# A change to a kernel

A Trainium2 kernel in Tile. Each change is traced through the code before it is run; then its result is given, and at the end why.

## The inputs

From the reference program:

~~~python
D_MODEL = 1024
BATCH = 1
SEQ = 1024
DEPTH = 2
A_HEADS = 4
A_KEY_DIM = 128
A_VAL_DIM = 128
A_KEY_WIDTH = A_HEADS * A_KEY_DIM
A_WIDTH = A_HEADS * A_VAL_DIM
HGRN_CHUNK = 64
B_WIDTH = D_MODEL - A_WIDTH
B_BLOCKS = 8
B_BLOCK_DIM = B_WIDTH // B_BLOCKS
B_CONV = 4
RG_C = 8.0
C_HEADS = 16
C_HEAD_DIM = D_MODEL // C_HEADS
Q_BLOCK = 128
D_FF = 2816
FFN_CONV = 3
EPS = 1e-6
N_EVEN = (DEPTH + 1) // 2
N_ODD = DEPTH // 2
EVEN_SIZES = (A_KEY_WIDTH, A_KEY_WIDTH, A_WIDTH, A_WIDTH, B_WIDTH, B_WIDTH)
EVEN_IN = sum(EVEN_SIZES)
ODD_SIZES = (D_MODEL, D_MODEL, D_MODEL, C_HEADS)
ODD_IN = sum(ODD_SIZES)
kernel_name = 'hybrid_hgrn2_rglru_fox_convffn'
_drawn_inputs = setup_inputs
def setup_inputs(seed: int = 0) -> dict:
    key = jax.random.key(seed)
    ks = jax.random.split(key, 20)
    f32 = jnp.float32
    nrm = jax.random.normal
    a0 = jax.random.uniform(ks[11], (N_EVEN, B_WIDTH), f32, 0.9 ** (1.0 / RG_C), 0.999 ** (1.0 / RG_C))
    return {
        'x': nrm(ks[0], (BATCH, SEQ, D_MODEL), f32),
        'norm_gains': 1.0 + 0.1 * nrm(ks[1], (DEPTH, 4, D_MODEL), f32),
        'even_w_in': nrm(ks[2], (N_EVEN, D_MODEL, EVEN_IN), f32) * D_MODEL ** -0.5,
        'hgrn_lb_logits': 0.1 * nrm(ks[3], (DEPTH + 1, A_KEY_WIDTH), f32),
        'hgrn_norm': 1.0 + 0.1 * nrm(ks[4], (N_EVEN, A_WIDTH), f32),
        'rg_conv_w': nrm(ks[5], (N_EVEN, B_CONV, B_WIDTH), f32) * B_CONV ** -0.5,
        'rg_conv_b': 0.01 * nrm(ks[6], (N_EVEN, B_WIDTH), f32),
        'rg_wa': nrm(ks[7], (N_EVEN, B_BLOCKS, B_BLOCK_DIM, B_BLOCK_DIM), f32) * B_BLOCK_DIM ** -0.5,
        'rg_ba': 0.01 * nrm(ks[8], (N_EVEN, B_WIDTH), f32),
        'rg_wx': nrm(ks[9], (N_EVEN, B_BLOCKS, B_BLOCK_DIM, B_BLOCK_DIM), f32) * B_BLOCK_DIM ** -0.5,
        'rg_bx': 0.01 * nrm(ks[10], (N_EVEN, B_WIDTH), f32),
        'rg_lambda': jnp.log(a0) - jnp.log1p(-a0),
        'even_w_out': nrm(ks[12], (N_EVEN, A_WIDTH + B_WIDTH, D_MODEL), f32) * (A_WIDTH + B_WIDTH) ** -0.5,
        'odd_w_in': nrm(ks[13], (N_ODD, D_MODEL, ODD_IN), f32) * D_MODEL ** -0.5,
        'fox_f_bias': jax.random.uniform(ks[14], (N_ODD, C_HEADS), f32, 1.0, 5.0),
        'odd_w_out': nrm(ks[15], (N_ODD, D_MODEL, D_MODEL), f32) * D_MODEL ** -0.5,
        'ffn_w_up': nrm(ks[16], (DEPTH, D_MODEL, 2 * D_FF), f32) * D_MODEL ** -0.5,
        'ffn_conv_w': nrm(ks[17], (DEPTH, FFN_CONV, 2 * D_FF), f32) * FFN_CONV ** -0.5,
        'ffn_conv_b': 0.01 * nrm(ks[18], (DEPTH, 2 * D_FF), f32),
        'ffn_w_down': nrm(ks[19], (DEPTH, D_FF, D_MODEL), f32) * D_FF ** -0.5,
    }
def setup_inputs(seed=0):
    import zlib
    import numpy as np
    out = dict(_drawn_inputs(seed))
    spreads = {}
    factors = {'hgrn_lb_logits': 8.0, 'rg_ba': 34.946, 'rg_bx': 25.755, 'ffn_conv_b': 4.76}
    for name, (base, spread) in spreads.items():
        noise = np.random.default_rng([zlib.crc32(name.encode()), seed]).standard_normal(out[name].shape)
        drawn = base * np.exp(spread * noise) if base else spread * noise
        out[name] = __import__('jax').numpy.asarray(drawn.astype(out[name].dtype))
    for name, factor in factors.items():
        out[name] = (out[name] * factor).astype(out[name].dtype)
    return out
~~~

## The kernel

This version passes the check below. Parts that the changes do not touch are left out, as marked.

~~~python
from contextlib import ExitStack
import concourse.bass as bass
import concourse.tile as tile
from concourse import mybir
from concourse.masks import make_identity
from concourse._compat import with_exitstack
F32 = mybir.dt.float32
F32R = mybir.dt.float32r
I32 = mybir.dt.int32
BF16 = mybir.dt.bfloat16
U8 = mybir.dt.uint8
AF = mybir.ActivationFunctionType
ALU = mybir.AluOpType
AX = mybir.AxisListType
PSUM = bass.MemoryType.PSUM
DRAM = bass.MemoryType.DRAM
P = 128
D = 1024
T = 1024
KT = D // P
HT = 512
NH = T // HT
DFF = 2816
FT = DFF // P
EPS = 1e-6
NEG = -3.0e38
NSLOT = 23
NHALF = 11
KEY_STEPS, SCORE_STEPS, GATE_STEPS, MIX_STEPS, OUT_STEPS = 26, 8, 14, 20, 20
NORM_STEPS, DOWN_NORM_STEPS, TURN_STEPS = ((36, 46), (36, 30)), (36, 56), 2
AHEAD = 6
HF = FT // 2
PASSES = ((0, 1), (2, 3)), ((0, 1), (2,), (3,))
# ... lines 34 to 54 left out
):
    nc = tc.nc
    act, dve, pe, pool = nc.scalar, nc.vector, nc.tensor, nc.gpsimd
    const = ctx.enter_context(tc.tile_pool(name="const", bufs=1))
    dram = ctx.enter_context(tc.tile_pool(name="dram", bufs=1, space=DRAM))
    small = ctx.enter_context(tc.tile_pool(name="small", bufs=3))
    psp = ctx.enter_context(tc.tile_pool(name="psp", bufs=2, space=PSUM))
    rawp = ctx.enter_context(tc.tile_pool(name="rawp", bufs=3))
    wp = ctx.enter_context(tc.tile_pool(name="wp", bufs=4))
    hpool = ctx.enter_context(tc.tile_pool(name="hpool", bufs=4))
    low = [False]
    pools = {}
    stage = [None]
    def open_stage(**bufs):
        if stage[0] is not None:
            stage[0].close()
        stage[0] = ExitStack()
        pools.clear()
        for name, n in bufs.items():
            pools[name] = stage[0].enter_context(tc.tile_pool(name=name, bufs=n, reuse_waits="tile"))
    def open_rows():
        open_stage(s4=NSLOT, s2=NHALF)
    open_rows()
    def slot(name, shape=(P, D), dt=F32):
        return pools["s4"].tile(list(shape), dt, tag="s4", name=name)
    def half_slot(name, shape=(P, HT), dt=F32):
        return pools["s2"].tile(list(shape), dt, tag="s2", name=name)
    def bank(name):
        return psp.tile([P, HT], F32, tag="b4", name=name, bufs=4)
    def pj():
        return psp.tile([P, HT], F32, tag="pj", name="pj")
    def tr():
        return psp.tile([P, 4, P], F32, tag="tr", name="tr")
    x_rows = [x[0, t * P : (t + 1) * P, :] for t in range(8)]
    out_rows = [out[0, t * P : (t + 1) * P, :] for t in range(8)]
    mids = [
        [dram.tile([P, D], F32, tag=f"mid{i}_{t}", name=f"mid{i}_{t}") for t in range(8)]
        for i in range(3)
    ]
    hidden = [
        {
            nm: [dram.tile([P, n, HT] if n > 1 else [P, HT], F32, tag=f"{nm}_{l}_{f}", name=f"{nm}_{l}_{f}") for f in range(HF)]
# ... lines 97 to 100 left out
    started = [dram.tile([P, 2, HT], F32, tag=f"started{f}", name=f"started{f}") for f in range(AHEAD)]
    ident = const.tile([P, P], F32, name="ident")
    make_identity(nc, ident)
    later = []
    def after(n, fn):
        later.append([n, fn])
    def run_later(force=False):
        for it in later:
            it[0] -= 1
        while later:
            due = [it for it in later if force or it[0] <= 0]
            if not due:
                break
            for it in due:
                later.remove(it)
                it[1]()
    def rsqrt(v, n, tagp):
        y = small.tile([P, n], F32, tag=f"ry{n}", name=f"ry_{tagp}")
        c = small.tile([P, n], F32, tag=f"rc{n}", name=f"rc_{tagp}")
        dve.tensor_scalar(
            out=y.bitcast(I32), in0=v.bitcast(I32), scalar1=-0.5, scalar2=float(0x5F3759DF),
            op0=ALU.mult, op1=ALU.add,
        )
        for _ in range(3):
            dve.tensor_tensor(out=c, in0=y, in1=y, op=ALU.mult)
            dve.scalar_tensor_tensor(out=c, in0=c, scalar=-0.5, in1=v, op0=ALU.mult, op1=ALU.mult)
            dve.scalar_tensor_tensor(out=y, in0=c, scalar=1.5, in1=y, op0=ALU.add, op1=ALU.mult)
        return y
    def log1p_into(o, e, tmp, tmp2):
        dve.tensor_scalar(out=tmp, in0=e, scalar1=2.0, scalar2=None, op0=ALU.add)
        dve.reciprocal(out=tmp, in_=tmp)
        dve.tensor_tensor(out=tmp, in0=tmp, in1=e, op=ALU.mult)
        dve.tensor_tensor(out=tmp2, in0=tmp, in1=tmp, op=ALU.mult)
        dve.tensor_scalar(out=o, in0=tmp2, scalar1=1.0 / 15.0, scalar2=None, op0=ALU.mult)
        for n in (13, 11, 9, 7, 5, 3):
            dve.scalar_tensor_tensor(out=o, in0=o, scalar=1.0 / n, in1=tmp2, op0=ALU.add, op1=ALU.mult)
        dve.scalar_tensor_tensor(out=o, in0=o, scalar=1.0, in1=tmp, op0=ALU.add, op1=ALU.mult)
    def load_split(src, a, alloc=None):
        b = HT // a
        raw = rawp.tile([P, a, b], F32, tag="raw", name="raw")
        nc.sync.dma_start(out=raw, in_=src)
        if alloc is None:
            hl = wp.tile([P, 2, a, b], F32R, tag="hl", name="hl")
        else:
            hl = alloc([P, 2, a, b])
        act.copy(hl[:, 0], raw)
        (pool if low[0] else dve).tensor_tensor(out=hl[:, 1], in0=raw, in1=hl[:, 0].bitcast(F32), op=ALU.subtract)
        return hl
    def split(hi, lo, src):
        act.copy(hi, src)
        dve.tensor_tensor(out=lo, in0=src, in1=hi.bitcast(F32), op=ALU.subtract)
    def mm3(o, wh, wl, xh, xl, start, stop, taps=False):
        pe.matmul(o, wh, xh, start=start, stop=False, skip_group_check=taps)
        pe.matmul(o, wh, xl, start=False, stop=False, skip_group_check=taps)
        pe.matmul(o, wl, xh, start=False, stop=stop, skip_group_check=taps)
    def load_cols(w, alloc=None):
        return [load_split(w[i].rearrange("p (k c) -> p k c", k=4), 4, alloc) for i in range(2)]
    def proj_steps(o, wt, h, half):
        hh, hl = h[half]
        for k in range(KT):
            w = wt[k // 4]
            mm3(o, w[:, 0, k % 4], w[:, 1, k % 4], hh[:, k, :], hl[:, k, :], k == 0, k == KT - 1)
            yield
    def proj_cols(o, wt, h, half):
        for _ in proj_steps(o, wt, h, half):
            run_later()
    def new_half(i):
        return tuple(hpool.tile([P, KT, HT], F32R, tag="hT", name=f"h{s}{i}") for s in "hl")
    def new_h():
        return [new_half(i) for i in range(NH)]
    def rows_cols():
        return [hpool.tile([P, KT, HT], F32, tag="hT", name=f"hb{i}") for i in range(NH)]
    def gain_bcast(l, i):
        gs = []
        for n in range(2):
            g = half_slot(f"gain{l}{i}")
            nc.gpsimd.dma_start(out=g, in_=gains[l, i, n * HT : (n + 1) * HT].partition_broadcast(P))
            gs.append(g)
        return gs
    def root(a, b):
        nv, y, c = (small.tile([P, 1], F32, tag=f"r{t}", name=f"r{t}") for t in "vyc")
        dve.tensor_scalar(out=a, in0=a, scalar1=D * EPS, scalar2=None, op0=ALU.add)
        dve.tensor_scalar(out=nv, in0=b, scalar1=a, scalar2=-0.5 / D, op0=ALU.add, op1=ALU.mult)
        dve.tensor_scalar(
            out=y.bitcast(I32), in0=nv.bitcast(I32), scalar1=-0.5, scalar2=float(0x5F3759DF - 2**30 - 2**22),
            op0=ALU.mult, op1=ALU.add,
        )
        for _ in range(3):
            dve.tensor_scalar(out=c, in0=y, scalar1=y, scalar2=nv, op0=ALU.mult, op1=ALU.mult)
            dve.scalar_tensor_tensor(out=y, in0=c, scalar=1.5, in1=y, op0=ALU.add, op1=ALU.mult)
        return y
    def moments(n, parts):
        if n == 1:
            return root(*parts)
        ss = small.tile([P, n], F32, tag=f"m{n}", name="ss")
        srcs = parts if isinstance(parts, list) else [parts]
        if len(srcs) == 2:
            dve.tensor_tensor(out=ss, in0=srcs[0], in1=srcs[1], op=ALU.add)
            dve.tensor_scalar(out=ss, in0=ss, scalar1=1.0 / D, scalar2=EPS, op0=ALU.mult, op1=ALU.add)
        else:
            dve.tensor_scalar(out=ss, in0=srcs[0], scalar1=1.0 / D, scalar2=EPS, op0=ALU.mult, op1=ALU.add)
        return rsqrt(ss, n, "m")
    def norm_rows(xts, g, spare=None):
        n = len(xts)
        ss = small.tile([P, n], F32, tag=f"ss{n}", name="ss")
        hts = []
        for i in range(n):
            ht = spare[i] if spare else slot("ht")
            act.activation(out=ht, in_=xts[i], func=AF.Square, accum_out=ss[:, i : i + 1])
            hts.append(ht)
        rs = moments(n, ss)
        for i in range(n):
# ... lines 213 to 219 left out
    def turns(ts, hts, h, new=None):
        new = new or tr
        def turn(t, ht, q):
            c0 = (t % 4) * P
            tp = new()
            for k in range(4):
                pe.transpose(tp[:, k, :], ht[:, (4 * q + k) * P : (4 * q + k + 1) * P], ident)
            if not isinstance(h[t // 4], tuple):
                act.copy(h[t // 4][:, 4 * q : 4 * q + 4, c0 : c0 + P], tp)
                return
            hh, hl = h[t // 4]
            split(hh[:, 4 * q : 4 * q + 4, c0 : c0 + P], hl[:, 4 * q : 4 * q + 4, c0 : c0 + P], tp)
        return [lambda t=t, ht=ht, q=q: turn(t, ht, q) for t, ht in zip(ts, hts) for q in range(2)]
    def turn_later(ts, hts, h, n, new=None, gap=TURN_STEPS):
        for i, fn in enumerate(turns(ts, hts, h, new)):
            after(n + gap * i, fn)
    def pre_norm(ts, xts, g, h):
        hts = norm_rows(xts, g)
        turn_later(ts, hts, h, NORM_STEPS[ts[0] // 4][ts[0] // 2 % 2], gap=1 if ts[0] == 6 else TURN_STEPS)
    def tok_proj(half, tiles, wsrc, xsrc, gpost, dst, tail, early, passes=((0, 1, 2, 3),), beside=None, part=None, kept={}, primed=None):
        nk = len(tiles)
        ss0 = small.tile([P, 4], F32, tag="ss0", name="ss0")
        ss1 = small.tile([P, 4], F32, tag="ss1", name="ss1")
        def product(nh, acc, ks):
            for k in ks:
                w = kept[k] if nh and k in kept else load_split(wsrc(k, nh), 1)
                if beside and nh == 0:
                    beside(k)
                at = tiles[k]
                for tt, o in acc.items():
                    ah = at[:, 0, tt * P : (tt + 1) * P]
                    al = at[:, 1, tt * P : (tt + 1) * P]
                    mm3(o, ah, al, w[:, 0, 0], w[:, 1, 0], k == ks[0], k == ks[-1])
                    run_later()
        acc = {tt: bank("dn") for tt in range(4)}
        product(0, acc, range(nk))
        y0, y1 = {}, {}
        for tt in range(4):
# ... lines 258 to 260 left out
        def squares(tts):
            for tt in tts:
                y1[tt] = slot("y1")
                if part:
                    dve.tensor_tensor(out=y1[tt][:, :HT], in0=acc[tt], in1=part[tt], op=ALU.add)
                    acc[tt] = y1[tt][:, :HT]
                junk = half_slot("junk") if len(tts) == 1 else y1[tt][:, HT:]
                act.activation(out=junk, in_=acc[tt], func=AF.Square, accum_out=ss1[:, tt : tt + 1])
        def gains(tts):
            for tt in tts:
                dve.tensor_tensor(out=y1[tt][:, HT:], in0=acc[tt], in1=gpost[1], op=ALU.mult)
        def load_res(tt):
            xt = slot("xt")
            nc.sync.dma_start(out=xt, in_=xsrc[4 * half + tt])
            return xt
        res, rest = {}, []
        for ps in passes:
            if part:
                acc = dict(enumerate([pj(), pj()] + [tr().rearrange("p a b -> p (a b)") for _ in range(2)]))
                product(1, acc, [nk - 1])
            else:
                acc = {tt: bank("dn") for tt in ps}
                product(1, acc, sorted(range(nk), key=lambda k: (k + 0.5 if k < len(kept) else (k - len(kept) + 0.7) * nk / (nk - len(kept)))))
            if early:
                squares(ps)
                if primed and ps == passes[-1]:
                    primed()
                if primed:
                    res = {tt: load_res(tt) for tt in ps}
                gains(ps)
            for n in range(0, len(ps), 2):
                tts = ps[n : n + 2]
                xts, spare = [], []
                last = len(tts) == 1
                if not early:
                    squares(tts)
                if last:
                    gains(tts)
                cols = slice(tts[0], tts[-1] + 1)
                rs = moments(len(tts), [ss0[:, cols], ss1[:, cols]])
                if not early and not last:
                    gains(tts)
                for i, tt in enumerate(tts):
                    xt = res.pop(tt) if tt in res else load_res(tt)
                    y, r = y1[tt], rs[:, i : i + 1]
# ... lines 306 to 312 left out
                    else:
                        nc.sync.dma_start(out=dst[4 * half + tt], in_=y)
                    xts.append(y)
                    spare.append(xt)
                rest.append(tail([4 * half + tt for tt in tts], xts, spare))
        for fn in rest:
            if fn:
                fn()
    def tail_to(hn, g):
        return lambda ts, xts, _: pre_norm(ts, xts, g, hn)
    def combined(raws, begun):
        a11, a12, a21, a22 = raws
        def split_of(src, eng):
            w = wp.tile([P, 2, 4, P], F32R, tag="hl", name="hl")
            act.copy(w[:, 0], src)
            eng.tensor_tensor(out=w[:, 1], in0=src, in1=w[:, 0].bitcast(F32), op=ALU.subtract)
            return w
        def mixed(eng, a, b, op):
            t = pools["ws"].tile([P, 4, P], F32, tag="ws", name="ws")
            eng.tensor_tensor(out=t, in0=a, in1=b, op=op)
            return t
        s1 = mixed(pool, a21, a22, ALU.add)
        if begun:
            s2 = mixed(dve, s1, a11, ALU.subtract)
            yield split_of(s2, dve)
            yield split_of(s1, dve)
            yield split_of(mixed(pool, a11, a21, ALU.subtract), dve)
            yield split_of(mixed(dve, a12, s2, ALU.subtract), dve)
            yield split_of(a22, dve)
            return
        yield split_of(a11, pool)
        yield split_of(s1, dve)
        s2 = mixed(dve, s1, a11, ALU.subtract)
        yield split_of(s2, dve)
        yield split_of(mixed(dve, a12, s2, ALU.subtract), dve)
        yield split_of(mixed(pool, a11, a21, ALU.subtract), dve)
        yield split_of(a12, pool)
        yield split_of(a22, dve)
    def up(l, hb, load_first, begin_down):
        cw = cws[l]
        def operand(own):
            shape = [P, 2, 4, HT]
            if own:
                return pools["ops"].tile(shape, F32R, tag="ops", name="op")
            return hpool.tile(shape, F32R, tag="hT", name="op")
        def split_k(b, k, src, eng=dve):
            act.copy(b[:, 0, k : k + 2], src)
            eng.tensor_tensor(out=b[:, 1, k : k + 2], in0=src, in1=b[:, 0, k : k + 2].bitcast(F32), op=ALU.subtract)
        def raw(f, s, i):
            own = s == 0 and "uraw" in pools
            name = "uraw" if own else "raw"
            t = (pools["uraw"] if own else rawp).tile([P, 4, P], F32, tag=name, name=name)
            nc.sync.dma_start(out=t, in_=w_up[l, s * FT + f, i].rearrange("p (k c) -> p k c", k=4))
            return t
        def tap(name="tap"):
            return pools["tap"].tile([P, HT], F32, tag="tap", name=name)
        def room(name):
            tag = "cc" if name == "c" else "cy"
            return pools[tag].tile([P, T], F32, tag=tag, name=name)
        def product(o, a, b, start):
            for k in range(4):
                mm3(o, a[:, 0, k], a[:, 1, k], b[:, 0, k], b[:, 1, k], start and k == 0, k == 3, True)
                run_later()
        def conv(s, f, c):
            ch = s * FT + f
            y = room("y")
            act.activation(out=y, in_=c, func=AF.Identity, scale=cw[:, 2, ch : ch + 1], bias=cw[:, 3, ch : ch + 1])
            for d in (1, 2):
                dve.scalar_tensor_tensor(
                    out=y[:, d:], in0=c[:, : T - d], scalar=cw[:, 2 - d, ch : ch + 1], in1=y[:, d:],
                    op0=ALU.mult, op1=ALU.add,
                )
            return y
        b11, b21 = operand(False), operand(False)
        for i, b in enumerate((b11, b21)):
            for k in (0, 2):
                split_k(b, k, hb[0][:, 4 * i + k : 4 * i + k + 2])
        first = [slice(0, HT), slice(HT, T)]
        order = [f + i * HF for f in range(HF) for i in range(2)]
        for n in range(0, AHEAD, 2):
            ws = [[], []]
            for i in range(2):
                for e, f in enumerate(order[n : n + 2]):
                    a = raw(f, 0, i)
                    w = wp.tile([P, 2, 4, P], F32R, tag="hl", name="hl")
                    act.copy(w[:, 0], a)
                    dve.tensor_tensor(out=w[:, 1], in0=a, in1=w[:, 0].bitcast(F32), op=ALU.subtract)
                    ws[e].append(w)
            xs = []
            for e in range(2):
                y, x, p1 = pj(), bank("x"), half_slot("p1")
                product(y, ws[e][0], b11, True)
                act.copy(x, y)
                act.copy(p1, y)
                nc.sync.dma_start(out=started[n + e][:, 0], in_=p1)
                xs.append(x)
            for e in range(2):
                c1 = half_slot("c1")
                product(xs[e], ws[e][1], b21, False)
                act.copy(c1, xs[e])
                nc.sync.dma_start(out=started[n + e][:, 1], in_=c1)
        run_later(True)
        open_stage(uraw=5, ws=4, cc=3, ops=4, cy=3, tap=4)
        def factors(n):
            f = order[n]
            return combined([raw(f, s, i) for s in range(2) for i in range(2)], n < AHEAD)
        ws = factors(0)
        early = [next(ws) for _ in range(2)]
        t2, t1, b22 = (operand(True) for _ in range(3))
        room2 = pools["ops"].tile([P, 2, 4, HT], F32, tag="ops", name="m")
        (h11, h21), (h12, h22) = ([[h[:, 4 * i + k : 4 * i + k + 2] for k in (0, 2)] for i in range(2)] for h in hb)
        for n in range(2):
            dve.tensor_tensor(out=h11[n], in0=h12[n], in1=h11[n], op=ALU.subtract)
            m = room2[:, 0, 2 * n : 2 * n + 2]
            dve.tensor_tensor(out=m, in0=h22[n], in1=h11[n], op=ALU.subtract)
            split_k(t2, 2 * n, m)
            dve.tensor_tensor(out=h21[n], in0=h21[n], in1=m, op=ALU.subtract)
        t3, t4 = operand(True), operand(False)
        def rest():
            for b, src in ((t1, h11), (t3, h12), (b22, h22), (t4, h21)):
                for n in range(2):
                    if b is t3:
                        dve.tensor_tensor(out=h12[n], in0=h22[n], in1=h12[n], op=ALU.subtract)
                    split_k(b, 2 * n, src[n])
                yield
        others = rest()
        next(others)
        def sums(n, g0, gt, c):
            f, d, s = order[n], hidden[l], c[:, first[0]]
            if f < HF:
                nc.sync.dma_start(out=d["a11"][f], in_=gt[:, first[0]])
                dve.tensor_tensor(out=s, in0=gt[:, first[0]], in1=gt[:, first[1]], op=ALU.subtract)
                nc.sync.dma_start(out=d["s3"][f], in_=s)
                return
            f -= HF
            nc.sync.dma_start(out=d["a2"][f], in_=gt.rearrange("p (h c) -> p h c", h=2))
            dve.tensor_tensor(out=g0[:, first[1]], in0=g0[:, first[1]], in1=gt[:, first[1]], op=ALU.add)
            dve.tensor_tensor(out=g0[:, first[0]], in0=g0[:, first[1]], in1=g0[:, first[0]], op=ALU.subtract)
            nc.sync.dma_start(out=d["s21"][f], in_=g0.rearrange("p (h c) -> p h c", h=2))
            dve.tensor_tensor(out=s, in0=gt[:, first[0]], in1=g0[:, first[0]], op=ALU.subtract)
            nc.sync.dma_start(out=d["s4"][f], in_=s)
        def begin(n):
            p1, c1 = tap("p1"), room("c")
            nc.sync.dma_start(out=p1, in_=started[n][:, 0])
            nc.sync.dma_start(out=c1[:, first[0]], in_=started[n][:, 1])
            return p1, c1
        g0 = None
        for n, f in enumerate(order):
            if n == FT - 4:
                load_first()
            more = factors(n + 1) if n + 1 < FT else begin_down()
            take, nxt = iter(early), []
            def ahead():
                nxt.append(next(more))
            y, z = pj(), bank("z")
            u2, q, c2 = tap("u2"), tap("q"), room("c")
            def second():
                dve.tensor_tensor(out=c2[:, first[1]], in0=y, in1=q, op=ALU.add)
            def third():
                dve.tensor_tensor(out=c1[:, first[1]], in0=z, in1=u2, op=ALU.add)
            if n < AHEAD:
                p1, c1 = begin(n)
                act.copy(y, p1)
                w = next(ws)
                product(y, next(take), t2, False)
                act.copy(u2, y)
                w2 = next(ws)
                product(z, next(take), t1, True)
                act.copy(q, z)
                w3 = next(ws)
                next(others, None)
                product(y, w, t3, False)
                second()
                ahead()
                next(others, None)
                product(z, w2, b22, False)
                third()
                ahead()
                next(others, None)
            else:
                c1, x, w3 = room("c"), bank("x"), None
                product(y, next(take), b11, True)
                act.copy(x, y)
                w = next(ws)
                product(z, next(take), t1, True)
                act.copy(q, z)
                w2 = next(ws)
                product(y, next(take), t2, False)
                act.copy(u2, y)
                w3 = next(ws)
                product(z, w, b22, False)
                third()
                w4 = next(ws)
                product(y, w2, t3, False)
                second()
                ahead()
                product(x, w3, b21, False)
                w3 = w4
                act.copy(c1[:, first[0]], x)
                ahead()
            gt = conv(0, f, c1)
            act.activation(out=gt, in_=gt, func=AF.Gelu_apprx_tanh)
            product(y, w3, t4, False)
            act.copy(c2[:, first[0]], y)
            if n + 1 >= AHEAD:
                ahead()
            vl = conv(1, f, c2)
            dve.tensor_tensor(out=gt, in0=gt, in1=vl, op=ALU.mult)
            sums(n, g0, gt, c1)
            g0, ws, early = gt, more, nxt
        open_rows()
    def down(l, xsrc, dst, tail, primed):
# ... lines 525 to 527 left out
        passes = PASSES[last]
        held, tens, kept, t2 = [None] * 4, {}, {}, {}
        made, st = [], {}
        def hold(b):
            held[b] = [hpool.tile([P, 8, HT], F32, tag="hT", name="wd"), None]
        def rest_of(b):
            held[b][1] = slot("we", (P, 2, HT))
            if b // 2 not in tens:
                tens[b // 2] = slot("wf", (P, 2, HT))
        def block(b, k):
            if k < 8:
                return held[b][0][:, k]
            return held[b][1][:, k - 8] if k < 10 else tens[b // 2][:, b % 2]
        def load_row(b, k):
            r0 = (b % 2 * HF + k) * P
            nc.sync.dma_start(out=block(b, k), in_=w_down[l, r0 : r0 + P, b // 2 * HT : (b // 2 + 1) * HT])
        b11, b21, b12, b22 = (lambda k, b=b: block(b, k) for b in range(4))
        rows = [(0, k) for k in (8, 9, 10)] + [(1, k) for k in (8, 9, 10)] + [(b, k) for b in (2, 3) for k in range(HF)]
        def less(out, a, b):
            dve.tensor_tensor(out=out, in0=a, in1=b, op=ALU.subtract)
        def make_t2(k):
            t2[k] = half_slot("t2")
            less(t2[k], b22(k), b11(k))
        def make_t4(k):
            dve.tensor_tensor(out=b21(k), in0=b21(k), in1=b11(k), op=ALU.add)
        products = [
            (lambda k: d["a11"][k], b11, None),
            (lambda k: d["a2"][k][:, 0], b21, lambda k: less(b11(k), b12(k), b11(k))),
            (lambda k: d["s21"][k][:, 0], lambda k: t2[k], make_t2),
            (lambda k: d["s21"][k][:, 1], b11, lambda k: less(b21(k), b21(k), b22(k))),
            (lambda k: d["s4"][k], b22, lambda k: less(b12(k), b22(k), b12(k))),
            (lambda k: d["s3"][k], b12, make_t4),
        ]
        steps = [(n, k, range(4)) for n in range(6) for k in range(HF)]
        steps += [(6 + p, k, tts) for p, tts in enumerate(passes) for k in range(HF)]
        raws = {}
        def fetch(i):
            n, k, tts = steps[i]
            cs = slice(tts[0] * P, (tts[-1] + 1) * P)
            src = products[n][0](k) if n < 6 else d["a2"][k][:, 1, cs]
            if i < 4:
                r = pools["uraw"].tile([P, 4, P], F32, tag="uraw", name="ar").rearrange("p a b -> p (a b)")
            elif i % 2 or i < 8:
                r = rawp.tile([P, HT], F32, tag="raw", name="ar")
# ... lines 572 to 574 left out
            nc.sync.dma_start(out=r, in_=src)
            raws[i] = r
        def keep(k):
            if k < 4 or last:
                if k % 4 == 0:
                    st["keep"] = hpool.tile([P, 4, 2, HT], F32R, tag="hT", name="kept")
                return st["keep"][:, k % 4]
            return slot("kept", (P, 2, HT), F32R) if k < 8 else None
        def make():
            i = len(made)
            if i == len(steps):
                return
            n, k, tts = steps[i]
            if i >= 4:
                for _ in range(2):
                    if rows:
                        b, kk = rows.pop(0)
                        if held[b] is None:
                            hold(b)
                        if kk >= 8 and held[b][1] is None:
                            rest_of(b)
                        load_row(b, kk)
                while st["fetched"] < min(i + 6, len(steps)):
                    fetch(st["fetched"])
                    st["fetched"] += 1
            if n < 6 and products[n][2]:
                products[n][2](k)
            r = raws.pop(i)
            a = st["ring"][:, i] if i < 4 else st["al"][i % 4]
            w_ = r.shape[-1]
            split(a[:, 0, :w_], a[:, 1, :w_], r)
            if n > 6 and k in kept:
                w = kept[k]
            else:
# ... lines 609 to 611 left out
                else:
                    w = wp.tile([P, 2, HT], F32R, tag="hl", name="hl")
                src = products[n][1](k) if n < 6 else b21(k)
                split(w[:, 0], w[:, 1], src)
            made.append((a, w))
        def early():
            st["ring"] = hpool.tile([P, 4, 2, HT], F32R, tag="hT", name="ring")
            for i in range(7):
                fetch(i)
            st["fetched"] = 7
            hold(1)
            for k in range(8):
                load_row(1, k)
            for _ in range(4):
                make()
                yield
        def load_first():
            hold(0)
            for k in range(8):
                load_row(0, k)
        def run():
# ... lines 633 to 635 left out
            sums = [[small.tile([P, 4], F32, tag=f"sq{h}{n}", name=f"sq{h}{n}", bufs=1) for n in range(2)] for h in range(2)]
            done = [0]
            def product(accs, start):
                n, _, tts = steps[done[0]]
                for k in range(HF):
                    a, w = made[done[0]]
                    done[0] += 1
                    while len(made) < min(done[0] + 3, len(steps)):
                        make()
                    for j, i in enumerate(tts):
                        cs = slice(j * P, (j + 1) * P)
                        mm3(accs[i], a[:, 0, cs], a[:, 1, cs], w[:, 0], w[:, 1], start and k == 0, k == HF - 1, True)
                        run_later()
            def square(h, n, i, src):
                act.activation(out=half_slot("junk"), in_=src, func=AF.Square, accum_out=sums[h][n][:, i : i + 1])
            def add(i, cs, o):
                dve.tensor_tensor(out=ys[i][:, cs], in0=o, in1=ys[i][:, cs], op=ALU.add)
            ya = [pj(), pj()] + [tr().rearrange("p a b -> p (a b)") for _ in range(2)]
            product(ya, True)
            for i in range(4):
                act.copy(ys[i][:, lo], ya[i])
            x = [bank("x") for _ in range(4)]
            product(x, True)
            for i in range(4):
                add(i, lo, x[i])
                square(0, 0, i, ys[i][:, lo])
            product(ya, False)
            for i in range(4):
                act.copy(ys[i][:, hi], ya[i])
            z = [bank("z") for _ in range(4)]
            product(z, True)
            for i in range(4):
                act.copy(ys[4 + i][:, hi], z[i])
            product(z, False)
            for i in range(4):
                add(i, hi, z[i])
                square(0, 1, i, ys[i][:, hi])
            def finish(h, tts):
                cols = slice(tts[0], tts[-1] + 1)
                rs = moments(len(tts), [sums[h][n][:, cols] for n in range(2)])
                xts, spare = [], []
                for i, tt in enumerate(tts):
                    xt = slot("xt")
                    nc.sync.dma_start(out=xt, in_=xsrc[4 * h + tt])
                    y, r = ys[4 * h + tt], rs[:, i : i + 1]
                    for n, cs in enumerate((lo, hi)):
                        dve.scalar_tensor_tensor(
                            out=y[:, cs], in0=y[:, cs], scalar=r, in1=gpost[n], op0=ALU.mult, op1=ALU.mult
# ... lines 684 to 709 left out
    def ffn(l, hb, xsrc, dst, tail, primed=None):
        load_first, early, run = down(l, xsrc, dst, tail, primed)
        up(l, hb, load_first, early)
        run()
    fgc = const.tile([P, 3, 4], F32, name="fgc")
    hvec = const.tile([P, 16], F32, name="hvec")
    vec = const.tile([P, 48], F32, name="vec")
    gcol = const.tile([P, KT], F32, name="gcol")
    sph = const.tile([P, 4], F32, name="sph")
    spn = const.tile([P, 4], F32, name="spn")
    cws = [const.tile([P, 4, 2 * FT], F32, name=f"cw{l}") for l in range(2)]
    ones = const.tile([P, P], F32, name="ones")
    fb = const.tile([16, 1], F32, name="fb")
    rh = const.tile([P, 4, 3], F32, name="rh")
    mask = const.tile([P, 4, P], U8, name="mask")
    cmask = const.tile([P, P], U8, name="cmask")
    negs = const.tile([P, P], F32, name="negs")
# ... lines 727 to 729 left out
    def mixer_vectors():
        lbv = vec[:, 0:12].rearrange("p (r h) -> p r h", r=3)
        mx = small.tile([P, 4], F32, tag="mx", name="mx", bufs=1)
        dve.tensor_tensor(out=mx, in0=lbv[:, 0], in1=lbv[:, 1], op=ALU.max)
        dve.tensor_tensor(out=mx, in0=mx, in1=lbv[:, 2], op=ALU.max)
        ex = small.tile([P, 3, 4], F32, tag="ex", name="ex", bufs=1)
# ... lines 736 to 746 left out
    def decay_vectors():
        lam = vec[:, 44:48]
        e = small.tile([P, 4], F32, tag="se", name="se", bufs=1)
        a1 = small.tile([P, 4], F32, tag="sa", name="sa", bufs=1)
        a2 = small.tile([P, 4], F32, tag="sb", name="sb", bufs=1)
        dve.scalar_tensor_tensor(out=e, in0=lam, scalar=-1.0, in1=lam, op0=ALU.mult, op1=ALU.min)
        act.activation(out=e, in_=e, func=AF.Exp)
        log1p_into(sph, e, a1, a2)
        dve.tensor_scalar(out=a1, in0=lam, scalar1=-1.0, scalar2=0.0, op0=ALU.mult, op1=ALU.max)
        dve.scalar_tensor_tensor(out=sph, in0=sph, scalar=2.0, in1=a1, op0=ALU.mult, op1=ALU.add)
        dve.tensor_scalar(out=sph, in0=sph, scalar1=4.0, scalar2=None, op0=ALU.mult)
        dve.tensor_scalar(out=spn, in0=sph, scalar1=-1.0, scalar2=None, op0=ALU.mult)
# ... lines 759 to 777 left out
    def value(hd, half, i):
        return vals[half][i // 2][:, i % 2, hd * P : (hd + 1) * P]
    def hgrn_blocks(hd):
        tiles = {}
        c0, c1, n1 = (fgc[:, i, hd : hd + 1] for i in range(3))
        prev = [None]
        def both(nm):
            if nm not in tiles:
                tiles[nm] = slot(nm, (P, NH, HT))
            return tiles[nm]
        def forget(half, o):
            fg = both("fg")[:, half]
            scaled(fg, o, half)
            act.activation(out=fg, in_=fg, func=AF.Tanh, scale=0.5)
            if half:
                decays()
# ... lines 794 to 808 left out
            def turn(half):
                kT = tr()
                for i in range(4):
                    pe.transpose(kT[:, i, :], both("kh")[:, half, i * P : (i + 1) * P], ident)
                act.copy(both("kt")[:, half], kT.rearrange("p a b -> p (a b)"))
            for half in range(NH):
                after(KEY_STEPS + 2 * half, lambda half=half: turn(half))
        def query(half, o):
            q, y = both("q")[:, half], half_slot("s")
            scaled(y, o, half)
            act.activation(out=q, in_=y, func=AF.Tanh, scale=0.5)
            dve.scalar_tensor_tensor(out=q, in0=q, scalar=1.0, in1=y, op0=ALU.add, op1=ALU.mult)
            dve.scalar_tensor_tensor(out=q, in0=q, scalar=0.5, in1=both("fg")[:, half], op0=ALU.mult, op1=ALU.mult)
        def gate(half, o):
            sg = both("sg")[:, half]
            scaled(sg, o, half)
            act.activation(out=sg, in_=sg, func=AF.Tanh, scale=0.5)
            after(SCORE_STEPS, lambda: scores(half))
# ... lines 827 to 858 left out
        def combine(half, states):
# ... lines 860 to 874 left out
            ss = small.tile([P, 4], F32, tag="ss4", name="ss4")
# ... lines 876 to 895 left out
    def rg_x(c):
        cc = slice(c, c + 1)
        bdw = const.tile([P, 2, P], F32, tag="bdw", name="bdw")
        nc.gpsimd.dma_start(out=bdw, in_=w_gates[c].rearrange("p (a b) -> p a b", a=2))
        xfs, gas, gxs, ws = (slot(n, (P, NH, HT)) for n in ("xf", "ga", "gx", "w"))
        def conv(half, o):
            xf, y = xfs[:, half], half_slot("s")
            scaled(y, o, half)
            o = y
            act.activation(out=xf, in_=o, func=AF.Identity, scale=cvw[:, 3, cc], bias=cvb[:, cc])
            for d in (1, 2, 3):
                wcol = cvw[:, 3 - d, cc]
                dve.scalar_tensor_tensor(
                    out=xf[:, d:], in0=o[:, : HT - d], scalar=wcol, in1=xf[:, d:], op0=ALU.mult, op1=ALU.add
                )
                if half:
                    dve.scalar_tensor_tensor(
                        out=xf[:, :d], in0=rh[:, c, 3 - d :], scalar=wcol, in1=xf[:, :d],
                        op0=ALU.mult, op1=ALU.add,
                    )
            if not half:
                dve.tensor_copy(rh[:, c, :], o[:, HT - 3 :])
            after(GATE_STEPS, lambda: gates(half))
# ... lines 919 to 936 left out
    def rg_y(c):
        def gelu(half, o):
            gy = half_slot("s")
            scaled(gy, o, half)
            act.activation(out=gy, in_=gy, func=AF.Gelu_apprx_tanh)
            def finish():
                dve.tensor_tensor(out=gy, in0=gy, in1=hs[c][:, half], op=ALU.mult)
                m = mix[4 + c][half] = slot("mix", (P, 2, HT), F32R)
                split(m[:, 0], m[:, 1], gy)
            after(MIX_STEPS, finish)
        return [(20 + c, gelu)]
    def block(evac, halves, wt, new=pj):
        for half in halves:
            o = new()
            for _ in proj_steps(o, wt, h, half):
                run_later()
            evac(half, o)
    rb = slot("rb", (P, NH, HT))
    def scaled(y, o, half):
        dve.tensor_tensor(out=y, in0=o, in1=rb[:, half], op=ALU.mult)
# ... lines 957 to 970 left out
    def root_squares(half, acc):
# ... lines 972 to 974 left out
        ss = small.tile([P, 4], F32, tag="rx", name="rx")
# ... lines 976 to 981 left out
        def spread():
            o = tr().rearrange("p a b -> p (a b)")
            pe.matmul(o, ones, acc, start=True, stop=True)
            act.copy(rb[:, half], o)
# ... lines 986 to 995 left out
        ws = []
# ... lines 997 to 1041 left out
    od = [[dram.tile([P, HT], F32, tag=f"od{j}_{i}", name=f"od{j}_{i}") for i in range(NH)] for j in range(8)]
    qa = dram.tile([16, 4, T], F32, tag="qa", name="qa")
    ka = dram.tile([16, 4, T], F32, tag="ka", name="ka")
    zd = dram.tile([16, T], F32, tag="zd", name="zd")
    gs = {}
    def gate_setup():
# ... lines 1048 to 1053 left out
        wr = rawp.tile([P, KT, 16], F32, tag="raw", name="wfr")
# ... lines 1055 to 1071 left out
    def gate_logits(half):
        wf = gs["wf"]
        o = pj()
        hh, hl = h3[half]
        for k in range(KT):
            pe.matmul(o, wf[:, k, :], hh[:, k, :], start=(k == 0), stop=False)
            pe.matmul(o, wf[:, k, :], hl[:, k, :], start=False, stop=(k == KT - 1))
        zt = half_slot("zt", (16, HT))
        act.copy(zt, o[32:48, :])
        dve.scalar_tensor_tensor(out=zt, in0=o[0:16, :], scalar=fb, in1=zt, op0=ALU.add, op1=ALU.add)
        nc.sync.dma_start(out=zd[:, half * HT : (half + 1) * HT], in_=zt)
    def gate_sums():
        z, e, s1, s2, ls = gs["seg"][:5]
        nc.sync.dma_start(out=z, in_=zd.rearrange("h (s c) -> (h s) c", c=P))
        dve.scalar_tensor_tensor(out=e, in0=z, scalar=-1.0, in1=z, op0=ALU.mult, op1=ALU.min)
        act.activation(out=e, in_=e, func=AF.Exp)
        log1p_into(ls, e, s1, s2)
        dve.tensor_scalar(out=z, in0=z, scalar1=0.0, scalar2=None, op0=ALU.min)
        dve.scalar_tensor_tensor(out=ls, in0=ls, scalar=-2.0, in1=z, op0=ALU.mult, op1=ALU.add)
        dve.tensor_tensor_scan(s1, ones, ls, 0.0, ALU.mult, ALU.add)
    def gate_rows():
        s1, pfx, c, crs = gs["seg"][2], gs["seg"][6], gs["seg"][7], gs["crs"]
        off = pj()
        pe.matmul(off[:, 0:2], pfx, s1[:, P - 2 : P], start=True, stop=True)
        offs = small.tile([P, 1], F32, tag="offs", name="offs", bufs=1)
# ... lines 1097 to 1111 left out
    bufs = {}
    def qkv_slots(par, nm):
        if (par, nm) not in bufs:
            if nm == "v":
                bufs[par, nm] = [slot("v", (P, 8, P), F32R) for _ in range(2)]
            else:
                bufs[par, nm] = [[slot(f"{nm}{n}", (P, T), F32R) for _ in range(2)] for n in range(2)]
        return bufs[par, nm]
    MINE = [slice(0, 64), slice(64, 128)]
    def evac_q(j, half, o):
        cs = slice(half * HT, (half + 1) * HT)
        q1, q2 = proj[j]["q"]
        for i in range(2):
            mine, oth = MINE[i], MINE[1 - i]
            act.mul(q1[i][mine, cs], o[mine, :], 0.125)
            nc.sync.dma_start(out=q1[i][oth, cs].bitcast(F32), in_=q1[i][mine, cs].bitcast(F32))
            dve.scalar_tensor_tensor(
                out=q2[i][0:64, cs], in0=o[mine, :], scalar=0.125,
                in1=q1[i][mine, cs].bitcast(F32), op0=ALU.mult, op1=ALU.subtract,
            )
    def evac_k(j, half, o):
        cs = slice(half * HT, (half + 1) * HT)
        k1, k2 = proj[j]["k"]
        for i in range(2):
            mine, oth = MINE[i], MINE[1 - i]
            act.copy(k1[i][mine, cs], o[mine, :])
            nc.sync.dma_start(out=k2[i][0:64, cs].bitcast(F32), in_=k1[i][mine, cs].bitcast(F32))
            dve.tensor_tensor(
                out=k1[i][oth, cs], in0=o[mine, :], in1=k1[i][mine, cs].bitcast(F32), op=ALU.subtract
            )
# ... lines 1142 to 1145 left out
        def finish():
            t = tr() if j == 7 else pj().rearrange("p (a b) -> p a b", b=P)
            for i in range(4):
                pe.transpose(t[:, i, :], vT[:, i * P : (i + 1) * P], ident)
            kb = slice(4 * half, 4 * half + 4)
            for i in range(2):
                mine, oth = MINE[i], MINE[1 - i]
                split(vs[i][:, kb, mine], vs[i][:, kb, oth], t[:, :, mine])
            if half:
                proj[j]["ready"] = True
        after(4, finish)
    EVAC = {"q": evac_q, "k": evac_k, "v": evac_v}
    COL = {"q": 0, "k": 8, "v": 16}
    def project(j, order):
        pr = proj[j] = {"ready": False, "scores": False}
        ws = {}
        def fetch(nm):
            alloc = None
            if j == 0 and nm == "v":
                alloc = lambda shape: slot("w0", shape, F32R)
            ws[nm] = load_cols(w_qkv[COL[nm] + j], alloc)
            pr[nm] = qkv_slots(j % 2, nm)
# ... lines 1168 to 1183 left out
    def aug(j):
        for nm, src in (("q", qa), ("k", ka)):
            for i in range(2):
                nc.sync.dma_start(out=proj[j][nm][1][i][64:68, :].bitcast(F32), in_=src[2 * j + i])
    GORD = [(0, 0), (1, 3), (0, 1), (1, 2), (1, 1), (0, 2), (1, 0), (0, 3)]
    GLAST = [(0, 0), (1, 1), (1, 0), (0, 1), (1, 3), (0, 2), (1, 2), (0, 3)]
    LOOK, LOOKLAST = 3, 6
    def attention():
# ... lines 1192 to 1199 left out
        nxt, cnt = 10**9, 0
# ... lines 1201 to 1209 left out
        def score(gi, b, c0):
# ... lines 1211 to 1216 left out
            if c0 == 0:
                st["nm"] = small.tile([P, 2], F32, tag="nm", name="nm", bufs=6)
                st["sm"] = small.tile([P, 2], F32, tag="sm", name="sm", bufs=6)
# ... lines 1220 to 1287 left out
        at = 0
# ... lines 1289 to 1302 left out
    EARLY = 2
    def load_mix(half, j):
        m = ms[half][j] = slot("m1", (P, 2, HT), F32R)
        oj = rawp.tile([P, HT], F32, tag="raw", name="oj")
        nc.sync.dma_start(out=oj, in_=od[j][half])
        act.copy(m[:, 0], oj)
        pool.tensor_tensor(out=m[:, 1], in0=oj, in1=m[:, 0].bitcast(F32), op=ALU.subtract)
    def out1(k, nh):
        return w_out1[k * P : (k + 1) * P, nh * HT : (nh + 1) * HT].unsqueeze(1)
# ... lines 1312 to 1314 left out
        def fetch():
            t0, k = turns[len(ready)]
            if t0 == 0:
                load_mix(0, k)
            ready.append(load_split(out1(k, 1), 1))
        for _ in range(EARLY):
# ... lines 1321 to 1336 left out
    def fill():
        for j in range(1, 8):
            yield from project(j, [(nm, half) for nm in "qkv" for half in range(NH)])
        for _ in early_out():
            run_later()
            yield
    filler = fill()
    done = [0]
    def more(n=1):
        for _ in range(n):
            if next(filler, 0) == 0:
                return False
            done[0] += 1
        return True
# ... lines 1351 to 1379 left out
    for _ in first:
# ... lines 1381 to 1419 left out
_INS = [
# ... lines 1421 to 1423 left out
_OUTS = [((1, 1024, 1024), "float32")]
# ... lines 1425 to 1429 left out
    def blocks(w):
        lead, n = w.shape[:-2], w.shape[-1]
        w = w.reshape(*lead, 2, 4, P, n // P, P)
        d = len(lead)
        return w.transpose(*range(d), d + 3, d, d + 2, d + 1, d + 4).reshape(*lead, n // P, 2, P, 4 * P)
# ... lines 1435 to 1462 left out
def kernel(**inputs):
# ... lines 1464 to 1471 left out
    for name in _INS:
        a = _np.ascontiguousarray(laid[name])
        arrays[f"in_{name}_dram"] = a
        args.append(nc.dram_tensor(f"in_{name}_dram", a.shape, _mybir.dt.from_np(a.dtype), kind="ExternalInput").ap())
    for i, (shape, dtype) in enumerate(_OUTS):
        dt = _mybir.dt.from_np(_np.dtype(dtype))
        args.append(nc.dram_tensor(f"out_{i}_dram", shape, dt, kind="ExternalOutput").ap())
# ... lines 1479 to 1484 left out
~~~

## The check

Each version is built for the chip and then run in the instruction-level simulator with its race detector on. The run must end, and the outputs must be finite and agree with the reference within bounds. A version can fail by a data race, a semaphore race, a deadlock, NaN or inf, wrong values, a read of memory that it has not written, or a refusal by the build. The simulator fills memory that was never written with NaN and refuses most reads of bytes that still belong to an earlier tile. Tile gives a tile its slot at its first write; tiles of one tag take their slots in the order in which the code first writes them, while other ready work may be reordered; a deadlock over slots is found when the kernel is built. The race detector takes semaphore waits and drains, with what follows from them, as order. Queue order serves between TensorE's matmuls and transposes, except in the row-tile case below; on another engine it does not order a compute instruction's write after an earlier compute instruction's read, whatever the distance. It also counts as data races, when nothing orders them, two engines on one PSUM bank and 32-partition quadrant, reads included; two matmuls from different row tiles of one tiling mode into one bank and quadrant; and two Pool instructions in which different Q7 cores both read or both write the same 16 partitions, the cores being counted from each operand's start partition. A wait on an engine's compute instruction covers its earlier compute instructions. Most reads of SBUF or PSUM bytes last written under another tensor's name are refused, padding included.

## Change 1, to the kernel above

~~~diff
--- before.py
+++ after.py
@@ -320,7 +320,7 @@
                 fn()
     def tail_to(hn, g):
         return lambda ts, xts, _: pre_norm(ts, xts, g, hn)
-    def combined(raws, begun):
+    def combined(raws, begun, busy=pool):
         a11, a12, a21, a22 = raws
         def split_of(src, eng):
             w = wp.tile([P, 2, 4, P], F32R, tag="hl", name="hl")
@@ -331,12 +331,12 @@
             t = pools["ws"].tile([P, 4, P], F32, tag="ws", name="ws")
             eng.tensor_tensor(out=t, in0=a, in1=b, op=op)
             return t
-        s1 = mixed(pool, a21, a22, ALU.add)
+        s1 = mixed(busy, a21, a22, ALU.add)
         if begun:
             s2 = mixed(dve, s1, a11, ALU.subtract)
             yield split_of(s2, dve)
             yield split_of(s1, dve)
-            yield split_of(mixed(pool, a11, a21, ALU.subtract), dve)
+            yield split_of(mixed(busy, a11, a21, ALU.subtract), dve)
             yield split_of(mixed(dve, a12, s2, ALU.subtract), dve)
             yield split_of(a22, dve)
             return
@@ -358,8 +358,8 @@
         def split_k(b, k, src, eng=dve):
             act.copy(b[:, 0, k : k + 2], src)
             eng.tensor_tensor(out=b[:, 1, k : k + 2], in0=src, in1=b[:, 0, k : k + 2].bitcast(F32), op=ALU.subtract)
-        def raw(f, s, i):
-            own = s == 0 and "uraw" in pools
+        def raw(f, s, i, own=None):
+            own = "uraw" in pools and (s == 0 or own)
             name = "uraw" if own else "raw"
             t = (pools["uraw"] if own else rawp).tile([P, 4, P], F32, tag=name, name=name)
             nc.sync.dma_start(out=t, in_=w_up[l, s * FT + f, i].rearrange("p (k c) -> p k c", k=4))
@@ -396,7 +396,7 @@
                     a = raw(f, 0, i)
                     w = wp.tile([P, 2, 4, P], F32R, tag="hl", name="hl")
                     act.copy(w[:, 0], a)
-                    dve.tensor_tensor(out=w[:, 1], in0=a, in1=w[:, 0].bitcast(F32), op=ALU.subtract)
+                    (dve if n else pool).tensor_tensor(out=w[:, 1], in0=a, in1=w[:, 0].bitcast(F32), op=ALU.subtract)
                     ws[e].append(w)
             xs = []
             for e in range(2):
@@ -415,9 +415,10 @@
         open_stage(uraw=5, ws=4, cc=3, ops=4, cy=3, tap=4)
         def factors(n):
             f = order[n]
-            return combined([raw(f, s, i) for s in range(2) for i in range(2)], n < AHEAD)
-        ws = factors(0)
-        early = [next(ws) for _ in range(2)]
+            raws = [raw(f, s, i, n == s == i == 1) for s in range(2) for i in range(2)]
+            return combined(raws, n < AHEAD, dve if n < 2 else pool)
+        made = [factors(n) for n in range(2)]
+        lead = [next(w) for w in made]
         t2, t1, b22 = (operand(True) for _ in range(3))
         room2 = pools["ops"].tile([P, 2, 4, HT], F32, tag="ops", name="m")
         (h11, h21), (h12, h22) = ([[h[:, 4 * i + k : 4 * i + k + 2] for k in (0, 2)] for i in range(2)] for h in hb)
@@ -436,7 +437,6 @@
                     split_k(b, 2 * n, src[n])
                 yield
         others = rest()
-        next(others)
         def sums(n, g0, gt, c):
             f, d, s = order[n], hidden[l], c[:, first[0]]
             if f < HF:
@@ -456,39 +456,67 @@
             nc.sync.dma_start(out=p1, in_=started[n][:, 0])
             nc.sync.dma_start(out=c1[:, first[0]], in_=started[n][:, 1])
             return p1, c1
+        begun = []
+        for n in range(2):
+            p1, c1 = begin(n)
+            y = pj()
+            act.copy(y, p1)
+            begun.append([y, bank("z"), tap("u2"), tap("q"), c1])
+        for (y, _, u2, _, _), w in zip(begun, lead):
+            product(y, w, t2, False)
+            act.copy(u2, y)
+        next(others)
+        lead = [next(w) for w in made]
+        for n, (_, z, _, q, _) in enumerate(begun):
+            product(z, lead[n], t1, True)
+            act.copy(q, z)
+            lead[n] = next(made[0])
+            next(others)
         g0 = None
         for n, f in enumerate(order):
             if n == FT - 4:
                 load_first()
-            more = factors(n + 1) if n + 1 < FT else begin_down()
-            take, nxt = iter(early), []
+            if n == 0:
+                ws, more = made
+                w, w2 = lead
+            elif n == 1:
+                more = factors(2)
+            else:
+                more = factors(n + 1) if n + 1 < FT else begin_down()
+                take = iter(early)
+            nxt = []
             def ahead():
                 nxt.append(next(more))
-            y, z = pj(), bank("z")
-            u2, q, c2 = tap("u2"), tap("q"), room("c")
+            c2 = room("c")
+            if n < 2:
+                y, z, u2, q, c1 = begun[n]
+            else:
+                y, z, u2, q = pj(), bank("z"), tap("u2"), tap("q")
             def second():
                 dve.tensor_tensor(out=c2[:, first[1]], in0=y, in1=q, op=ALU.add)
             def third():
                 dve.tensor_tensor(out=c1[:, first[1]], in0=z, in1=u2, op=ALU.add)
             if n < AHEAD:
-                p1, c1 = begin(n)
-                act.copy(y, p1)
-                w = next(ws)
-                product(y, next(take), t2, False)
-                act.copy(u2, y)
-                w2 = next(ws)
-                product(z, next(take), t1, True)
-                act.copy(q, z)
-                w3 = next(ws)
+                if n == 1:
+                    w, w2, w3 = early
+                elif n:
+                    p1, c1 = begin(n)
+                    act.copy(y, p1)
+                    w = next(ws)
+                    product(y, next(take), t2, False)
+                    act.copy(u2, y)
+                    w2 = next(ws)
+                    product(z, next(take), t1, True)
+                    act.copy(q, z)
+                if n != 1:
+                    w3 = next(ws)
                 next(others, None)
                 product(y, w, t3, False)
                 second()
                 ahead()
-                next(others, None)
                 product(z, w2, b22, False)
                 third()
                 ahead()
-                next(others, None)
             else:
                 c1, x, w3 = room("c"), bank("x"), None
                 product(y, next(take), b11, True)
@@ -514,7 +542,7 @@
             act.activation(out=gt, in_=gt, func=AF.Gelu_apprx_tanh)
             product(y, w3, t4, False)
             act.copy(c2[:, first[0]], y)
-            if n + 1 >= AHEAD:
+            if n == 0 or n + 1 >= AHEAD:
                 ahead()
             vl = conv(1, f, c2)
             dve.tensor_tensor(out=gt, in0=gt, in1=vl, op=ALU.mult)
~~~

### Trace

1. Hunks in order.
 - `combined` takes `busy=pool`; `s1` and `a11 - a21` (begun branch) run on `busy` (tag `ws`).
 - `raw` takes `own`, which can send an s=1 tile to `uraw` rather than `rawp`.
 - The first loop of `up` makes the low part of `w` on Pool for n=0 (tag `hl`).
 - `factors` passes `n == s == i == 1` and engine dve for n<2; `made` holds two generators and `lead` their first yields.
 - The lone `next(others)` moves down.
 - `begun` is built: `begin(0)`, `begin(1)`, two `pj`, two `z` banks, four more `tap` tiles, two `cc`. The t2 and t1 products of n=0 and n=1 run before the main loop, with `others` advanced between.
 - The main loop special-cases n=0 and n=1, `next(others, None)` goes from three calls to one, and n=0 gets a third `ahead()`.

2. Generator order. A begun generator yields s2, s1, d=a11-a21, e=a12-s2, f=a22. `lead` first holds s2_0, s2_1, multiplied with t2. The second `lead` holds s1_0, s1_1, multiplied with t1. In the loop `lead[0] = next(made[0])` gives d0. At n=1 `product(z, lead[n], t1, True)` still reads lead[1]=s1_1, since only lead[0] was replaced; then lead[1]=e0. Main n=0: `w, w2 = lead` is d0, e0, and `w3 = next(ws)` is f0. These meet t3, b22, t4, the same pairs as before.

3. Is n=1 fed correctly? At n=0 `more` is made[1], already past s2_1 and s1_1. Three `ahead()` calls append d1, e1, f1, the third through `if n == 0 or ...`. `early` becomes these three and `w, w2, w3 = early` unpacks exactly three. `more = factors(2)` gives s2_2, s1_2 in two calls. n=2 takes the else branch, so `take = iter(early)` is set before its first use. n=5 calls `ahead` three times as before, and n=6 takes the unchanged path. At n=21 `begin_down()` supplies its first yields as before. `early` is unbound at n=0, but no n=0 line reads it.

4. `others`. Its steps are t1, t3, b22, t4. One call precedes the t1 products, two fall in the z loop (t3, b22), and one at main n=0 makes t4 before `product(y, w3, t4, False)`. Each operand is written before its first read. At n=1 and later the None default absorbs the exhausted generator.

5. `ops` slots (4). First writes go m, t2, t1, t3, then b22, which needs a freed slot. m's last readers are `split_k(t2, ...)` and `h21[n] - m`, both earlier in the code. t4 is in `hT`: hb[0], hb[1], b11, b21 fill four. It needs hb[1], whose last reads are the t3 and b22 splits, and both precede t4. t4 reads h21 from hb[0], which is still held. No cycle.

6. `uraw` (5) and `raw` (3). factors(0) loads a11, a12 into `uraw` and a21, a22 into `raw`. factors(1) loads a11, a12 into `uraw`, a21 into `raw` (i=0 makes the chain false) and a22 into `uraw`: five and three exactly. Without the fifth placement a fourth `raw` would have been wanted. factors(2), at n=1, wants two of each. By then d0, e0, f0, d1, e1, f1 have consumed every raw of both generators, so slots come free by earlier code. The first loop's `raw` tiles end with their subtracts.

7. `ws` (4). s1_0, s2_0, s1_1, s2_1 fill it. d0 is fifth: s1_0 ended with its split in the second `lead`. e0 is sixth: s1_1 ended there too, while s2_0 is still read by e0. d1 and e1 find s2_0 and d0 finished; s2_1 lasts until e1. Closed.

8. `hl` (4). Order: s2_0, s2_1, s1_0, s1_1, d0, e0, f0, d1, e1, f1, s2_2, s1_2. Each against the one four back: d0 after product s2_0; e0 after s2_1; f0 after s1_0; d1 after s1_1; e1 after d0's product (issued before the first `ahead`); f1 after e0's; s2_2 after f0's; s1_2 after d1's. All earlier in code.

9. `tap` (4) receives six early tiles: would p1_0, p1_1, u2_0, u2_1, q_0, q_1 deadlock? Slots come at first write, and that is the order. `act.copy(y, p1)` for both n is before any u2 or q write, so q_0 and q_1 take the p1 slots. u2_0..q_1 then hold all four. begin(2)'s p1 comes after n=0's `second` and `third` released u2_0 and q_0.

10. `cc` (3). c1_0, c1_1 and c2_0 are held. c2_1 is first written in n=1's `second()`, after conv(1) and `sums` of n=0 ended c2_0 and c1_0. At n=2, c1_2 finds n=0's slots finished, and n=1's work precedes it. `cy` is unchanged in order.

11. PSUM. `pj` has two banks, y0 and y1; nothing else asks for `pj`, as `run_later(True)` emptied the queue before. n=2's y follows `act.copy(c2[:, first[0]], y)` of n=0. z0 and z1 fit in four `b4`. The sharp point is `act.copy(y, p1)` then start=False: the Trainium skill's PSUM page says ScalarE writes do not set the written bits, and a matmul without first_mm adds only where the bit is set. Each `pj` bank last took a full [128, 512] product from the AHEAD loop (six products over two banks), with start on the first matmul and no later clear. All bits are set, so p1 is added to. Between u2's copy and t3's product, no start=True reaches y's bank; z's start=True clears z's own bank only.

12. Values. u2 = y after t2, q = z after t1, c2 upper = y+q, c1 upper = z+u2, with y and z taken from `begun[n]`: the same sums in the same order. The closures read the loop's current y, z, u2, q, c1. `started[0]` and `started[1]` were written by the AHEAD loop's DMAs under those same tile names; Tile tracks the read after write.

13. Engines. Pool in the n=0 split works on SBUF fp32 into F32R, all starting at partition 0, the same form as `load_split` with `low`; each core stays on its own partitions. DVE for s1 and d has both inputs at partition 0, so there is no quadrant mismatch. Cross-engine order on `w` halves comes from Tile's waits. Stage sizes do not change.

14. Omitted lines, parts of `run` and `fetch` among them, do not alter these pools within `up`. No fault was found. The riskiest new access is the preloaded y1 held across both early products. It is closed by the two `pj` banks with bits set by the AHEAD products, and by `w, w2, w3 = early` receiving exactly three tiles. The forecast is a pass, with slot order in `tap` and `hl` as the remaining risk.

Verdict before the run: it passes the check (chance of passing: 90 in 100).

### Result

The version passed the check. It also gave the right result on a Trainium2 chip.

## Why change 1 passed

A near version deadlocked:

~~~text
DeadlockException: Deadlock detected!
Tile raw_4127 (needed by I-4128, InstDMACopy from kernel.py::365) is waiting for a slot of tag 'raw' (without tag= or offset=, a tile's tag is its name) of pool 'rawp' (bufs=3); all of that tag's slots are held by raw_4117, raw_4119, raw_4125.
Tile uraw_4334 (needed by I-4335, InstDMACopy from kernel.py::365) is waiting for a slot of tag 'uraw' (without tag= or offset=, a tile's tag is its name) of pool 'uraw' (bufs=5); all of that tag's slots are held by uraw_4113, uraw_4115, uraw_4121, uraw_4123, uraw_4332.
[cut]
~~~

From that version to this one:

~~~diff
--- before.py
+++ after.py
@@ -359,6 +359,6 @@
             act.copy(b[:, 0, k : k + 2], src)
             eng.tensor_tensor(out=b[:, 1, k : k + 2], in0=src, in1=b[:, 0, k : k + 2].bitcast(F32), op=ALU.subtract)
-        def raw(f, s, i):
-            own = s == 0 and "uraw" in pools
+        def raw(f, s, i, own=None):
+            own = "uraw" in pools and (s == 0 or own)
             name = "uraw" if own else "raw"
             t = (pools["uraw"] if own else rawp).tile([P, 4, P], F32, tag=name, name=name)
@@ -416,5 +416,6 @@
         def factors(n):
             f = order[n]
-            return combined([raw(f, s, i) for s in range(2) for i in range(2)], n < AHEAD, dve if n < 2 else pool)
+            raws = [raw(f, s, i, n == s == i == 1) for s in range(2) for i in range(2)]
+            return combined(raws, n < AHEAD, dve if n < 2 else pool)
         made = [factors(n) for n in range(2)]
         lead = [next(w) for w in made]
~~~

The riskiest place is `made = [factors(n) for n in range(2)]` with `lead = [next(w) for w in made]`: two blocks' raw tiles are alive before either generator gives its third factor. `rawp` has 3 slots for tag `raw`, `uraw` has 5. By the code, `factors(0)` takes two of each. `n == s == i == 1` is true only for block 1's a22, so `factors(1)` takes three `uraw` and one `raw`: 5 and 3, an exact fit.

The near version lacks that argument, so block 1's a22 wants a fourth `raw` slot. Its message shows this: `raw_4127` waits while `raw_4117`, `raw_4119` and `raw_4125` hold the tag; by the load order these are likely a21 and a22 of block 0 and a21 of block 1. Block 0's a21 is released only by `a11 - a21`, its a22 only by the last split, and both factors come after block 1's `s1`, which needs the waiting tile. Their `hl` and `ws` slots follow that order too. The `uraw_4334` line, likely block 2's a12, is a consequence of the same stall.

The rule, from the description of the check and the message, is that a tag's slots are given in order of first write and the next tile waits while all of that tag's slots are held.

The trace in hindsight. The forecast was right. Step 6 decided it: it counted five `uraw` and three `raw` and saw that "a fourth `raw` would have been wanted" without the new argument, which is what the near version's message shows. It did not follow how that fourth tile closes a cycle. Steps 7 to 10 recount correctly for `ws`, `hl`, `tap` and `cc`, and step 3's three factors for block 1 match the unpacking. The pass settles the slot-order doubt left in step 14 and the preloaded `pj` banks of step 11 in the simulator; the separate chip run also gave the right result. Step 14 took it that the left-out lines do not alter these pools, which the printed code does not show; the change does not touch those lines.

To carry over. When a change starts two blocks before the first is consumed, count every live tile per tag against its `bufs`, and check that each slot's releasing read comes in the code before the tile that needs the slot.
